# A change to a kernel

A Trainium2 kernel in Tile. Each change is traced through the code before it is run; then its result is given, and at the end why.

## The inputs

From the reference program:

~~~python
D_MODEL = 1024
BATCH = 1
SEQ = 256
DEPTH = 2
GRID_W = 64
CTX_LEN = 256
N_EVEN = (DEPTH + 1) // 2
N_ODD = DEPTH // 2
MOD_CHUNKS = 6
DN_HEADS = 4
DN_DK = 128
DN_DV = 128
DN_SHORT_CONV = 5
DN_CHUNK = 64
QK_W = DN_HEADS * DN_DK
V_W = DN_HEADS * DN_DV
QKV_W = 2 * QK_W + V_W
AB_W = 2 * 2 * DN_HEADS
Z_W = V_W
DN_W = V_W
FN_GROUPS = 4
FN_GROUP_W = 128
FN_W = FN_GROUPS * FN_GROUP_W
HYB_IN_W = QKV_W + AB_W + Z_W + FN_W
MIX_W = DN_W + FN_W
CONF_D = D_MODEL
CONF_K = 31
MOE_EXPERTS = 32
MOE_GROUPS = 8
EXPERTS_PER_GROUP = MOE_EXPERTS // MOE_GROUPS
MOE_GROUP_SCORE_K = 2
MOE_TOP_K = 2
MOE_FF = 512
NORM_EPS = 1e-6
POS_BASE = 10000.0
kernel_name = 'hybrid_deltanet_fnet_conformer_moe_dit'
_drawn_inputs = setup_inputs
def setup_inputs(seed: int = 0) -> dict:
    key = jax.random.key(seed)
    ks = jax.random.split(key, 28)
    f32 = jnp.float32
    d = D_MODEL
    def nrm(k, shape, scale):
        return jax.random.normal(k, shape, f32) * scale
    dt = jnp.exp(jax.random.uniform(ks[11], (N_EVEN, 2, DN_HEADS), f32, math.log(1e-3), math.log(1e-1)))
    return {
        'x': nrm(ks[0], (BATCH, SEQ, d), 1.0),
        'c': nrm(ks[1], (BATCH, d), 1.0),
        'ctx': nrm(ks[2], (BATCH, CTX_LEN, d), 1.0),
        'c_ctx': nrm(ks[3], (d,), 1.0),
        'ada_w': nrm(ks[4], (DEPTH, d, MOD_CHUNKS * d), 0.5 * d ** -0.5),
        'ada_b': nrm(ks[5], (DEPTH, MOD_CHUNKS * d), 0.02),
        'norm1_g': 1.0 + nrm(ks[6], (DEPTH, d), 0.05),
        'norm2_g': 1.0 + nrm(ks[7], (DEPTH, d), 0.05),
        'hyb_w_in': nrm(ks[8], (N_EVEN, d, HYB_IN_W), d ** -0.5),
        'dn_conv_w': nrm(ks[9], (N_EVEN, DN_SHORT_CONV, QKV_W), DN_SHORT_CONV ** -0.5),
        'dn_a_log': jnp.log(jax.random.uniform(ks[10], (N_EVEN, 2, DN_HEADS), f32, 1.0, 16.0)),
        'dn_dt_bias': dt + jnp.log(-jnp.expm1(-dt)),
        'dn_onorm_g': 1.0 + nrm(ks[12], (N_EVEN, DN_DV), 0.05),
        'hyb_w_out': nrm(ks[13], (N_EVEN, MIX_W, d), MIX_W ** -0.5),
        'conf_w1': nrm(ks[14], (N_ODD, d, 2 * CONF_D), d ** -0.5),
        'conf_b1': nrm(ks[15], (N_ODD, 2 * CONF_D), 0.02),
        'conf_dw_w': nrm(ks[16], (N_ODD, CONF_K, CONF_D), CONF_K ** -0.5),
        'conf_dw_b': nrm(ks[17], (N_ODD, CONF_D), 0.02),
        'conf_ln_g': 1.0 + nrm(ks[18], (N_ODD, CONF_D), 0.05),
        'conf_ln_b': nrm(ks[19], (N_ODD, CONF_D), 0.02),
        'conf_w2': nrm(ks[20], (N_ODD, CONF_D, d), CONF_D ** -0.5),
        'conf_b2': nrm(ks[21], (N_ODD, d), 0.02),
        'router_w': nrm(ks[22], (d, MOE_EXPERTS), d ** -0.5),
        'router_bias': nrm(ks[23], (MOE_EXPERTS,), 0.01),
        'moe_w_gate': nrm(ks[24], (DEPTH, MOE_EXPERTS, d, MOE_FF), d ** -0.5),
        'moe_w_up': nrm(ks[25], (DEPTH, MOE_EXPERTS, d, MOE_FF), d ** -0.5),
        'moe_w_down': nrm(ks[26], (DEPTH, MOE_EXPERTS, MOE_FF, d), MOE_FF ** -0.5),
        'final_g': 1.0 + nrm(ks[27], (d,), 0.05),
    }
def setup_inputs(seed=0):
    import zlib
    import numpy as np
    out = dict(_drawn_inputs(seed))
    spreads = {}
    factors = {'ctx': 2.998,
     'c_ctx': 4.466,
     'dn_onorm_g': 4.13,
     'conf_b1': 8.0,
     'conf_dw_b': 8.0,
     'conf_ln_g': 6.789,
     'conf_ln_b': 8.0,
     'conf_b2': 8.0}
    for name, (base, spread) in spreads.items():
        noise = np.random.default_rng([zlib.crc32(name.encode()), seed]).standard_normal(out[name].shape)
        drawn = base * np.exp(spread * noise) if base else spread * noise
        out[name] = jnp.asarray(drawn.astype(out[name].dtype))
    for name, factor in factors.items():
        out[name] = (out[name] * factor).astype(out[name].dtype)
    return out
~~~

## The kernel

This version passes the check below. Parts that the changes do not touch are left out, as marked.

~~~python
import math
from contextlib import ExitStack
import numpy as np
import concourse.bass as bass
import concourse.tile as tile
from concourse import mybir
F32 = mybir.dt.float32
I32 = mybir.dt.int32
AF = mybir.ActivationFunctionType
ALU = mybir.AluOpType
PSUM = bass.MemoryType.PSUM
RIGHT = "right"
ADA_LAT = 2.6
ADA_PRIO = 8
NRA = 2
PE_TILES, ACT_TILES = (7,), (0, 2, 4)
ORDER = (0, 1, 3, 2, 5, 4, 6, 7)
NR1, NRX, NR2 = 3, 3, 9
P = 128
D = 1024
KT = 8
T = 256
NH = 4
EPS = 1e-6
QSCALE = 128.0 ** -0.5
CONST_COLS = {}
MIX_COLS = {}
COL_COLS = {}
ROW_COLS = {}
def _layout(table, items):
    off = 0
    for name, n in items:
        table[name] = (off, off + n)
        off += n
    return off
LEVELS = (8, 16)
N_CM = _layout(CONST_COLS, [
    ("ident", 128), ("ones", 128), ("tlt", 128), ("slot", 128), ("fold", 128), ("sel2", 8), ("selab", 32),
    ("rank_l", 16), ("iota8", 8), ("pr", 16), ("pc", 256),
])
N_CX = _layout(MIX_COLS, [
    ("lhs_d", 256), ("rg_m", 128), ("cum", 256), ("half", 256), ("strict", 128), ("incl", 128),
    ("lev", 64 * len(LEVELS)), ("bd8", 64), ("blk8", 128), ("d8", 8), ("bd4", 4),
    ("cs", 512), ("ss", 512), ("cw", 128), ("sw", 128),
])
N_COL = _layout(COL_COLS, [
    ("ada_b", 96), ("n1", 16), ("n2", 16), ("cw", 60), ("b1", 16), ("dww", 248), ("dwb", 8),
    ("lng", 8), ("lnb", 8), ("b2", 8), ("fin", 8),
])
N_ROW = _layout(ROW_COLS, [("rb", 32), ("alog", 8), ("dtb", 8), ("on", 128)])
def _consts():
    cm = np.zeros((P, N_CM), np.float32)
    cx = np.zeros((P, N_CX), np.float32)
    def put(name, a):
        c, tab = (cm, CONST_COLS) if name in CONST_COLS else (cx, MIX_COLS)
        lo, hi = tab[name]
        c[:, lo:hi] = np.asarray(a, np.float32).reshape(P, hi - lo)
    i = np.arange(P)
    r, q = i[:, None], i[None, :]
    same = (r // 64) == (q // 64)
    lt, gt, le, ge = (same & (r < q)), (same & (r > q)), (same & (r <= q)), (same & (r >= q))
    def two(f, b):
        return np.stack([f, b], 1)
    def chunk(m):
        out = np.zeros((P, 64), bool)
        out[:64] = m[:64, :64]
        out[64:] = m[64:, 64:]
        return out
    put("ident", np.eye(P))
    put("lhs_d", two(gt, lt))
    put("rg_m", two(chunk(le), chunk(ge)))
    put("cum", two(le, ge))
    put("half", two(np.broadcast_to(r < 64, (P, P)), np.broadcast_to(r >= 64, (P, P))))
    put("strict", two(chunk(lt), chunk(gt)))
    put("incl", two(chunk(le), chunk(ge)) * QSCALE)
    a, b = (i % 32)[:, None], np.arange(32)[None, :]
    lev = []
    for s in LEVELS:
        low = ((a // (2 * s)) == (b // (2 * s))) & ((a // s) % 2 == 1) & ((b // s) % 2 == 0)
        up = ((a // (2 * s)) == (b // (2 * s))) & ((a // s) % 2 == 0) & ((b // s) % 2 == 1)
        lev.append(two(low, up))
    put("lev", np.stack(lev, 1))
    put("bd8", ((i % 64)[:, None] // 8) == (np.arange(64)[None] // 8))
    put("blk8", (r // 8) == (q // 8))
    put("d8", (i % 8)[:, None] == np.arange(8)[None])
    put("bd4", ((i % 32)[:, None] // 8) == np.arange(4)[None])
    put("tlt", r < q)
    put("ones", np.ones((P, P)))
    s2 = np.zeros((P, 8))
    sab = np.zeros((P, 32))
    for j in range(4):
        for m in range(8):
            s2[32 * j + m, m] = 1
        for m in range(32):
            sab[32 * j + m, m] = 1
    put("sel2", s2)
    put("selab", sab)
    t = np.arange(T)
# ... lines 99 to 111 left out
    def axis(n):
        an = np.arange(n, dtype=np.float32)[:, None] * omega[None, :]
        return np.concatenate([np.sin(an), np.cos(an)], -1)
# ... lines 115 to 117 left out
class Ring:
    def __init__(self, nc, plan):
        self.nc = nc
        self.plan = plan
        self.at = {}
        self.issued = 0
        self.queue = {}
        self.free = []
        self.once = []
    def add(self, tiles, once=()):
        self.free = list(tiles) + self.free + list(once)
        self.once = self.once + list(once)
        self.pump()
    def pump(self):
        while self.issued < len(self.plan):
            kind, src = self.plan[self.issued]
            if kind is None:
                self.nc.sync.dma_start(*src)
                self.issued += 1
                continue
            if not self.free:
                return
            t = self.free.pop(0)
# ... lines 141 to 146 left out
    def can(self, kind, n):
        return len(self.queue.get(kind, ())) >= n
    def take(self, n, kind="w"):
        q = self.queue[kind]
        ids, self.queue[kind] = q[:n], q[n:]
        assert len(ids) == n
        return ids, [self.at[j] for j in ids]
    def done(self, ids):
        for i in ids:
            t = self.at.pop(i)
            if not any(t is o for o in self.once):
                self.free.append(t)
        self.pump()
    def state(self):
        return dict(self.at), self.issued, {k: list(v) for k, v in self.queue.items()}, list(self.free)
    def restore(self, st):
        self.at, self.issued, self.queue, self.free = dict(st[0]), st[1], {k: list(v) for k, v in st[2].items()}, list(st[3])
class Streams:
    def __init__(self):
        self.t = 0.0
        self.s = []
    def add(self, gen, prio, ready=None):
        self.s.append([self.t if ready is None else ready, prio, len(self.s), gen])
    def run(self):
        while self.s:
            can = [x for x in self.s if x[0] <= self.t]
            if not can:
                self.t = min(x[0] for x in self.s)
                continue
# ... lines 176 to 183 left out
def build(nc, tc, A, ctx, dbg=None):
    dbg = dbg or {}
    ve, se, ge, te = nc.vector, nc.scalar, nc.gpsimd, nc.tensor
    cst = ctx.enter_context(tc.tile_pool(name="cst", bufs=1))
    cm = cst.tile([P, N_CM], F32, name="cm")
    col = cst.tile([P, N_COL], F32, name="col")
    row = cst.tile([P, N_ROW], F32, name="row")
    xT = cst.tile([P, KT, T], F32, name="xT")
    cv = cst.tile([P, KT, 2], F32, name="cv")
    rw = cst.tile([P, KT, 32], F32, name="rw")
    mods = cst.tile([P, 2, 48], F32, name="mods")
    modc = cst.tile([P, 16], F32, name="modc")
    eps = cst.tile([P, 1], F32, name="eps")
    sil = cst.tile([P, KT, 62], F32, name="sil")
    cx = None
    def C(name, r=None, **kw):
        if name in CONST_COLS:
            lo, hi = CONST_COLS[name]
            v = cm[:, lo:hi]
        else:
            lo, hi = MIX_COLS[name]
            v = cx[:, lo:hi]
        return v.rearrange(r, **kw) if r else v
    def CC(name):
        lo, hi = COL_COLS[name]
        return col[:, lo:hi]
    def RR(name):
        lo, hi = ROW_COLS[name]
        return row[:, lo:hi]
# ... lines 213 to 222 left out
    def blk(ap, j):
        b = ap[:, 512 * j:512 * (j + 1)].rearrange("(k p) f -> p k f", p=P)
        return [b[:, 0:4], b[:, 4:8]]
    def rsqrt_bc(out, ps, scale):
        se.activation(out, ps, AF.Ln, bias=eps, scale=scale)
        se.activation(out, out, AF.Exp, scale=-0.5)
    def rsqrt_newton(y, x, t):
        ve.tensor_scalar(y.bitcast(I32), x.bitcast(I32), -0.5, float(0x5f3759df), op0=ALU.mult, op1=ALU.add)
        for _ in range(4):
            ve.tensor_tensor(t, y, y, op=ALU.mult)
            ve.scalar_tensor_tensor(t, t, -0.5, x, op0=ALU.mult, op1=ALU.mult)
            ve.scalar_tensor_tensor(y, t, 1.5, y, op0=ALU.add, op1=ALU.mult)
    def MOD(l, i):
        return mods[:, l, 8 * i:8 * i + 8]
    def wblk():
        ids, (a, b) = ring.take(2)
        va = a.rearrange("p (k f) -> p k f", k=4)
        vb = b.rearrange("p (k f) -> p k f", k=4)
        return ids, lambda k, lo, hi: (va if k < 4 else vb)[:, k % 4, lo:hi]
    def slots(name, n):
        pool = ctx.enter_context(tc.tile_pool(name=name, bufs=1, side=RIGHT, reuse_waits="tile"))
        return [pool.tile([P, 2048], F32, name=f"{name}_{i}") for i in range(n)]
    def expert_plan(l, e):
        out = []
        for w in (A["gate"], A["up"]):
            v = w[l, e].rearrange("(p k) f -> p (k f)", p=P)
            out += [v[:, 0:2048], v[:, 2048:4096]]
        for h in range(2):
            out.append(A["down"][l, e, 256 * h:256 * h + 256].rearrange("(k p) d -> p k d", p=P))
        return out
    with ExitStack() as c0:
        ma = c0.enter_context(tc.tile_pool(name="ma", bufs=1))
        h2 = c0.enter_context(tc.tile_pool(name="h2", bufs=2))
        pps = c0.enter_context(tc.tile_pool(name="pps", bufs=1, space=PSUM))
        cx = ma.tile([P, N_CX], F32, name="cx")
        wab = ma.tile([P, KT, 32], F32, name="wab")
        ge.memset(wab, 0.0)
        wi = A["hyb_w_in"]
        sbc = ma.tile([P, D], F32, name="sbc")
        plan = []
        def add(kind, units):
            plan.extend((kind, u) for u in units)
        def blk2(ap, j):
            return [ap[:, 512 * j + 256 * u:512 * j + 256 * u + 256].rearrange("(k p) f -> p k f", p=P) for u in range(2)]
        for j in range(4):
            add("w", blk(A["ada_a"], j))
        add(None, [(sbc, A["cbc"]), (row, A["row"]), (wab[:, :, 0:16], wi[:, 1536:1552].rearrange("(k p) f -> p k f", p=P))])
        add("w", blk2(wi, 1))
        add(None, [(cx, A["cx"]), (rw, A["rw"])])
        wf = blk2(wi[:, 2064:], 0) + blk2(wi[:, 1552:], 0)
        for i, u in enumerate(blk2(wi, 2) + blk2(wi, 0)):
            add("w", [u])
            add("f", [wf[i]])
        wo = [blk(A["hyb_w_out"], j) for j in range(2)]
        add("w", [wo[0][1], wo[1][1], wo[0][0], wo[1][0]])
        for e in range(32):
            add("w", expert_plan(0, e))
        for j in range(2):
            add("w", blk(A["conf_w1"], j) + blk(A["conf_w1"], j + 2))
        for j in range(2):
            add("w", blk(A["conf_w2"], j))
        for e in range(32):
            add("w", expert_plan(1, e))
        ring = Ring(nc, plan)
        at = slots("rc", NRA)
        aring = Ring(nc, [("a", A["ada_t"][128 * j:128 * j + 128]) for j in range(80)])
        S = Streams()
        kT = ma.tile([P, NH, 512], F32, name="kT")
        qT = ma.tile([P, NH, 256], F32, name="qT")
        vtm = ma.tile([P, NH, 4, 128], F32, name="vtm")
        ftm = ma.tile([P, 2, 512], F32, name="ftm")
        ztm = ma.tile([P, 2, 512], F32, name="ztm")
        onum = ma.tile([P, 2, 512], F32, name="onum")
        mix = ma.tile([P, KT, 256], F32, name="mix")
        ktm = ma.tile([P, NH, 4, 128], F32, name="ktm")
        Ub = [ma.tile([P, 8, 64], F32, name=f"Ub{i}") for i in range(NH)]
        for i in range(NH):
            ge.memset(Ub[i], 0.0)
        gt_ = ma.tile([P, 4, 8], F32, name="gt_")
        bt_ = ma.tile([P, 4, 8], F32, name="bt_")
        quad = ma.tile([P, 4, 4, 8], F32, name="quad")
        cds = ma.tile([P, 2, 4, 8], F32, name="cds")
        sc4 = ma.tile([P, 4, NH, 8], F32, name="sc4")
        bp, necg, btl, qecg = (sc4[:, i] for i in range(4))
        btlm = ma.tile([P, NH, 8, 2], F32, name="btlm")
        kss4, kn4, kt4 = (ma.tile([P, NH, 4], F32, name=n) for n in ("kss4", "kn4", "kt4"))
        nqs = ma.tile([P, NH, 4], F32, name="nqs")
        q.dma_start(vtm.rearrange("p a b c -> p (a b c)").rearrange("p (k t) -> p k t", k=KT), A["ctxin"])
        ring.add(slots("ra", NR1), [v.rearrange("p a b -> p (a b)") for v in (kT, mix)])
        dec4 = [ma.tile([P, 2, 4, 64], F32, name=f"dec{i}") for i in range(2)]
        dec4 += [mix[:, 2 * i:2 * i + 2].rearrange("p d (t c) -> p d t c", t=4) for i in range(2)]
        ready = set()
        def ada_first(pool):
            pa = pps.tile([P, 512], F32, name="pa", tag="ada")
            for bi in range(4):
                for r in range(2):
                    ids, (w,) = ring.take(1)
                    w = w.rearrange("p (k f) -> p k f", k=4)
                    for g in range(4):
                        te.matmul(pa[32 * g:32 * g + 32, :], sil[:, 4 * r + g, 30 - 2 * bi:62 - 2 * bi], w[:, g],
                                  start=(bi == 0 and r == 0), stop=(bi == 3 and r == 1))
                    ring.done(ids)
                    yield 1.0, 1.9
            sb = pool.tile([P, 512], F32, name="adasb", tag="rstd", bufs=1)
            se.copy(sb, pa)
            pm = pps.tile([P, 512], F32, name="pm", tag="ada")
            for i in range(4):
                te.matmul(pm[:, 8 * i:8 * i + 8], sb[:, 128 * i:128 * i + 128], C("sel2"), start=True, stop=True)
            bias = CC("ada_b")[:, 0:16].rearrange("p (b i) -> p b i", i=4)
            src = pm[:, 0:32].rearrange("p (i b m) -> p b i m", i=4, m=2)
            ve.tensor_tensor(mods[:, 0, 0:16].rearrange("p (b i) -> p b i", i=4), src[:, :, :, 0], bias, op=ALU.add)
            ve.tensor_tensor(modc[:, 0:16].rearrange("p (b i) -> p b i", i=4), src[:, :, :, 1], bias, op=ALU.add)
            yield 1.2, 0.5
        def ada_rest():
            se.activation(sbc, sbc, AF.Silu)
            aring.add([t[:, o:o + 1024] for t in at for o in (0, 1024)])
            for n in range(80):
                l, j = (0, 16 + n) if n < 32 else (1, n - 32)
                ids, (w,) = aring.take(1, "a")
                if n % 3 == 2:
                    ge.tensor_tensor(w, w, sbc, op=ALU.mult)
                    se.activation(w, w, AF.Copy, accum_out=mods[:, l, j:j + 1])
                else:
                    ve.scalar_tensor_tensor(w, w, 1.0, sbc, op0=ALU.mult, op1=ALU.mult, accum_out=mods[:, l, j:j + 1])
                aring.done(ids)
                if n == 7:
                    ve.tensor_tensor(mods[:, 0, 16:24], mods[:, 0, 16:24], CC("ada_b")[:, 16:24], op=ALU.add)
                yield 0.0, ADA_LAT
            ring.add(at)
            ve.tensor_tensor(mods[:, 0, 24:48], mods[:, 0, 24:48], CC("ada_b")[:, 24:48], op=ALU.add)
            ve.tensor_tensor(mods[:, 1], mods[:, 1], CC("ada_b")[:, 48:96], op=ALU.add)
        lev = C("lev", "p (l d c) -> p l d c", l=len(LEVELS), d=2)
        rgm = C("rg_m", "p (d c) -> p d c", d=2)
        stm = C("strict", "p (d c) -> p d c", d=2)
        icm = C("incl", "p (d c) -> p d c", d=2)
        def bt4(m, n=4):
            return m.unsqueeze(2).to_broadcast([m.shape[0], 2, n, m.shape[-1]])
        def hps(name):
            return pps.tile([P, 512], F32, name=name, tag="hd", bufs=4)
        def head(hd):
            dh = [slice(4 * d + hd, 4 * d + hd + 1) for d in range(2)]
            kz = ktm[:, hd]
            sq = h2.tile([P, 512], F32, name="sqk", tag="T", bufs=1)
            se.activation(sq, kT[:, hd], AF.Square)
            yield 0.0, 0.8
            pt = hps("ptk")
            for tt in range(4):
                te.transpose(pt[:, 128 * tt:128 * tt + 128], kT[:, hd, 128 * tt:128 * tt + 128], ident)
            se.copy(kz, pt.rearrange("p (a b) -> p a b", a=4))
            pn = hps("pn")
            for tt in range(4):
                te.matmul(pn[:, tt:tt + 1], sq[:, 128 * tt:128 * tt + 128], ones[:, 0:1], start=True, stop=True)
            kss, kn = kss4[:, hd], kn4[:, hd]
            ve.tensor_scalar(kss, pn[:, 0:4], EPS, None, op0=ALU.add)
            rsqrt_newton(kn, kss, kt4[:, hd])
            ve.tensor_tensor(kss, kss, kn, op=ALU.mult)
            ve.tensor_tensor(kn, kn, kn, op=ALU.mult)
            ready.add(("kn", hd))
            qh = quad[:, :, :, hd::4]
            for i in (0, 2):
                ve.tensor_tensor(qh[:, i], qh[:, i], kn.unsqueeze(2).to_broadcast([P, 4, 2]), op=ALU.mult)
            for hf in range(2):
                rs = slice(64 * hf, 64 * hf + 64)
                ve.tensor_copy(sc4[rs, :, hd, hf::2], qh[rs, :, :, 0])
                for tp in range(2):
                    s0_ = 2 * (1 - tp) + (1 - hf)
                    ve.tensor_copy(sc4[rs, :, hd, s0_:s0_ + 5:4], qh[rs, :, tp::2, 1])
            half = C("half", "p (d c) -> p d c", d=2)
            for e in range(2):
                for d in range(2):
                    ve.tensor_scalar(btlm[:, hd, e::2, d], btl[:, hd, e::2], half[:, e ^ d, 0:1], None, op0=ALU.mult)
            pk = hps("pk")
            pkv = pk.rearrange("p (t c) -> p t c", t=4)
            for tt in range(4):
                te.matmul(pkv[:, tt], kT[:, hd, 128 * tt:128 * tt + 128], kT[:, hd, 128 * tt:128 * tt + 128], start=True, stop=True)
            dec = dec4[hd]
            AT = h2.tile([P, 2, 4, 64], F32, name="AT", tag="B")
            bv = qh[:, 0].rearrange("p t d -> p d t")
            ge.tensor_tensor(AT, bv.unsqueeze(3).to_broadcast([P, 2, 4, 64]), bt4(stm), op=ALU.mult)
            ge.tensor_tensor(AT, dec, AT, op=ALU.mult)
            dI = h2.tile([P, 2, 2, 64], F32, name="dI", tag=f"D{hd}", bufs=1)
            ge.tensor_tensor(dI, dec[:, :, 2:4], bt4(icm, 2), op=ALU.mult)
            for hf in range(2):
                rs = slice(64 * hf, 64 * hf + 64)
                ve.tensor_tensor(AT[rs], pkv[rs, :, rs].unsqueeze(1).to_broadcast([64, 2, 4, 64]), AT[rs], op=ALU.mult)
            A8 = AT.rearrange("p d t c -> p (d t) c")
            tmp = h2.tile([P, 8, 64], F32, name="tmp", tag="T", bufs=1)
            ge.tensor_tensor(tmp, A8, C("bd8").unsqueeze(1).to_broadcast([P, 8, 64]), op=ALU.mult)
            cmp_ = h2.tile([P, 8, 8], F32, name="cmp_", tag="G")
            ve.tensor_reduce(cmp_, tmp.rearrange("p s (b c) -> p s c b", b=8), axis=mybir.AxisListType.X, op=ALU.add)
            ve.tensor_tensor(cmp_, C("d8").unsqueeze(1).to_broadcast([P, 8, 8]), cmp_, op=ALU.subtract)
            R = h2.tile([P, 8, 8, 8], F32, name="R", tag="A")
            ge.tensor_tensor(R, cmp_.unsqueeze(2).to_broadcast([P, 8, 8, 8]),
                             C("d8").unsqueeze(1).unsqueeze(3).to_broadcast([P, 8, 8, 8]), op=ALU.mult)
            yield 1.8, 9.0
            pA = hps("pA")
            te.matmul(pA, C("blk8"), R.rearrange("p s j c -> p (s j c)"), start=True, stop=True)
            pAv = pA.rearrange("p (d t j c) -> p d t j c", d=2, t=4, j=8)
            U8 = h2.tile([P, 2, 4, 8], F32, name="U8", tag="H")
            ve.tensor_copy(U8.rearrange("p d t c -> p (d t) c"), C("d8").unsqueeze(1).to_broadcast([P, 8, 8]))
            sub = h2.tile([P, 2, 4, 8], F32, name="sub", tag="I")
            for i in range(1, 8):
                for d in range(2):
                    c = i if d == 0 else 7 - i
                    js = slice(0, c + 1) if d == 0 else slice(c, 8)
                    ve.tensor_tensor(sub[:, d, :, js], pAv[:, d, :, js, c], U8[:, d, :, js], op=ALU.mult)
                    ve.tensor_reduce(U8[:, d, :, c], sub[:, d, :, js], axis=mybir.AxisListType.X, op=ALU.add)
            Uc = h2.tile([P, 8, 32], F32, name="Uc", tag="J")
            Tc = h2.tile([P, 8, 32], F32, name="Tc", tag="K")
            Vc = h2.tile([P, 8, 32], F32, name="Vc", tag="L")
            ve.tensor_tensor(Uc.rearrange("p s (b c) -> p s b c", b=4),
                             U8.rearrange("p d t c -> p (d t) c").unsqueeze(2).to_broadcast([P, 8, 4, 8]),
# ... lines 435 to 457 left out
            def pair(s, hf):
                b0, b1 = 2 * hf, 2 * hf + 1
                return (b0, b1) if s < 4 else (b1, b0)
            U = Ub[hd]
# ... lines 462 to 489 left out
            if hd + 2 < NH:
                S.add(head(hd + 2), hd + 2)
            while ("v", hd) not in ready:
                yield 0.0, 0.5
            St = None
            for st in range(8):
# ... lines 496 to 500 left out
                if st == 4:
                    while ("q", hd) not in ready:
                        yield 0.0, 0.5
                    ve.tensor_tensor(qecg[:, hd, 4:8], qecg[:, hd, 4:8], nqs[:, hd], op=ALU.mult)
# ... lines 505 to 508 left out
                    Pm = h2.tile([P, 2, 2, 64], F32, name="Pm", tag=f"N{hd}", bufs=1)
# ... lines 510 to 512 left out
                r_ = h2.tile([P, 128], F32, name="r_", tag=f"r{hd}", bufs=1)
# ... lines 514 to 526 left out
                vn = h2.tile([P, 128], F32, name="vn", tag=f"vn{hd}", bufs=1)
                vt2 = h2.tile([P, 2, 128], F32, name="vt2", tag=f"vt{hd}", bufs=1)
# ... lines 529 to 535 left out
                if st < 7:
                    pS = hps("pS")
                    Sn = h2.tile([P, 2, 128], F32, name="Sn", tag=f"S{hd}")
# ... lines 539 to 546 left out
                if isx:
# ... lines 548 to 552 left out
                    o2 = h2.tile([P, 128], F32, name="o2", tag=f"o{hd}", bufs=1)
# ... lines 554 to 559 left out
                yield (1.2 if isx else 0.6), 0.75
            ready.add(("o", hd))
        def wide_b(pj, h):
            def wnext_f():
                while not ring.can("f", 1):
                    yield 0.0, 1.0
                ids, (w,) = ring.take(1, "f")
                return ids, w.rearrange("p (k f) -> p k f", k=KT)
            for dst, fn in ((ftm, AF.Copy), (ztm, AF.Silu)):
                for u in range(2):
                    ids, w = yield from wnext_f()
                    pp = pps.tile([P, 512], F32, name="pp", tag="wide")
# ... lines 572 to 581 left out
            for g in range(4):
                pf = pps.tile([P, 512], F32, name="pf", tag="wide")
# ... lines 584 to 586 left out
                gf = pj.tile([P, 512], F32, name="gf", tag="sq")
                se.copy(gf, pf)
                yield 1.8, 0.6
                pf2 = pps.tile([P, 512], F32, name="pf2", tag="wide")
# ... lines 591 to 593 left out
                yield 0.9, 0.0
            ready.add("wide")
            yield 0.0, 0.0
        def bulk():
            c9 = ExitStack()
            pj = c9.enter_context(tc.tile_pool(name="pj", bufs=2))
# ... lines 600 to 608 left out
            ps = pps.tile([P, 512], F32, name="ssq", tag="bulk", bufs=2)
            for k in range(KT):
                sq = pj.tile([P, 512], F32, name="sq", tag="sq")
# ... lines 612 to 614 left out
            rstd = pj.tile([P, 512], F32, name="rstd", tag="rstd", bufs=1)
            rsqrt_bc(rstd, ps, 1.0 / D)
            h = pj.tile([P, KT, 512], F32, name="h", bufs=1)
# ... lines 618 to 621 left out
            yield from ada_first(pj)
            S.add(ada_rest(), ADA_PRIO)
            acol = ma.tile([P, 2, 8], F32, name="acol")
            n1 = CC("n1")
# ... lines 626 to 634 left out
            pab = pps.tile([P, 512], F32, name="pab", tag="bulk", bufs=2)
# ... lines 636 to 639 left out
            abs_ = pj.tile([P, 512], F32, name="abs_", tag="rstd", bufs=1)
            se.copy(abs_, pab)
            yield 2.0, 0.0
            def gates_a():
                pab2 = pps.tile([P, 512], F32, name="pab2", tag="ada")
                for tt in range(4):
                    te.matmul(pab2[:, 16 * tt:16 * tt + 16], abs_[:, 128 * tt:128 * tt + 128], C("selab")[:, 0:16], start=True, stop=True)
                ab = ma.tile([P, 4, 16], F32, name="ab")
                ve.tensor_copy(ab, pab2[:, 0:64].rearrange("p (a b) -> p a b", a=4))
                ea = ma.tile([P, 8], F32, name="ea")
                sp = ma.tile([P, 4, 8], F32, name="sp")
                sp2 = ma.tile([P, 4, 8], F32, name="sp2")
# ... lines 652 to 661 left out
            def gates_b():
                gps = pps.tile([P, 512], F32, name="gps", tag="ada")
# ... lines 664 to 671 left out
                ecum = ma.tile([P, 2, 4, 8], F32, name="ecum")
# ... lines 673 to 680 left out
            def decays():
                for hd in range(NH):
                    gv = gt_.rearrange("p t (d h) -> p d t h", d=2)[:, :, :, hd]
                    rg = h2.tile([P, 2, 4, 64], F32, name="rg", tag="A")
                    ge.tensor_tensor(rg, gv.unsqueeze(3).to_broadcast([P, 2, 4, 64]), bt4(rgm), op=ALU.mult)
                    pd = hps("pd")
                    for d in range(2):
                        te.matmul(pd[:, 256 * d:256 * d + 256], C("lhs_d")[:, 128 * d:128 * d + 128], rg[:, d], start=True, stop=True)
                    se.activation(dec4[hd], pd.rearrange("p (d t c) -> p d t c", d=2, t=4), AF.Exp)
            def conv(dst, ps_, tile_i, nseg):
                w5 = CC("cw").rearrange("p (j m) -> p j m", j=5)[:, :, tile_i]
                d3 = dst.rearrange("p (s t) -> p s t", s=nseg)
                p3 = ps_.rearrange("p (s t) -> p s t", s=nseg)
                se.activation(d3, p3, AF.Copy, scale=w5[:, 2:3])
                for j in (0, 1, 3, 4):
                    o = j - 2
                    a, b = max(0, -o), 256 - max(0, o)
                    ve.scalar_tensor_tensor(d3[:, :, a:b], p3[:, :, a + o:b + o], w5[:, j:j + 1], d3[:, :, a:b], op0=ALU.mult, op1=ALU.add)
            def v_out(hd, vT):
                pt = pps.tile([P, 512], F32, name="ptv", tag="bulk", bufs=2)
                for tt in range(4):
                    te.transpose(pt[:, 128 * tt:128 * tt + 128], vT[:, 128 * tt:128 * tt + 128], ident)
                while ("kn", hd) not in ready:
                    yield 0.0, 0.5
                ve.tensor_tensor(vtm[:, hd], pt.rearrange("p (a b) -> p a b", a=4), kss4[:, hd].unsqueeze(2).to_broadcast([P, 4, 128]), op=ALU.mult)
                ready.add(("v", hd))
                yield 0.9, 0.0
            def wnext(kind="w"):
                while not ring.can(kind, 1):
                    yield 0.0, 1.0
                ids, (w,) = ring.take(1, kind)
                return ids, w.rearrange("p (k f) -> p k f", k=KT)
            def proj_head(w, hd, n):
                pp = pps.tile([P, 512], F32, name="pp", tag="bulk", bufs=2)
                o = 128 * (hd % 2)
                for k in range(KT):
                    te.matmul(pp[:, 0:n], w[:, k, o:o + 128], h[:, k, 512 - n:512], start=k == 0, stop=k == KT - 1)
                return pp
# ... lines 719 to 735 left out
            for hd in range(NH):
                if hd % 2 == 0:
                    ids, w = yield from wnext()
                pp = proj_head(w, hd, 512)
                if hd % 2 == 1:
                    ring.done(ids)
                vT = pj.tile([P, 512], F32, name="vT", tag="vT")
                conv(vT, pp, 8 + hd, 2)
                se.activation(vT, vT, AF.Silu)
                yield 7.0, 0.0
                if late:
                    yield from v_out(*late)
                late = (hd, vT)
            for hd in range(NH):
                if hd % 2 == 0:
                    ids, w = yield from wnext()
                pp = proj_head(w, hd, 256)
                if hd % 2 == 1:
                    ring.done(ids)
                conv(qT[:, hd], pp[:, 0:256], hd, 1)
                se.activation(qT[:, hd], qT[:, hd], AF.Silu)
                yield 3.5, 0.0
                if hd == 0:
                    yield from v_out(*late)
            pn = pps.tile([P, 512], F32, name="pnq", tag="ada")
            for hd in range(NH):
                sq = pj.tile([P, 512], F32, name="sqq", tag="sq")
                se.activation(sq[:, 0:256], qT[:, hd], AF.Square)
                for tt in range(2):
                    te.matmul(pn[:, 2 * hd + tt:2 * hd + tt + 1], sq[:, 128 * tt:128 * tt + 128], ones[:, 0:1], start=True, stop=True)
            qss, qn, qt = (ma.tile([P, NH, 2], F32, name=n) for n in ("qss", "qn", "qt"))
            ve.tensor_scalar(qss, pn[:, 0:8].rearrange("p (h t) -> p h t", h=NH), EPS, None, op0=ALU.add)
            rsqrt_newton(qn, qss, qt)
            for hf in range(2):
                rs = slice(64 * hf, 64 * hf + 64)
                ve.tensor_copy(nqs[rs, :, hf::2], qn[rs])
                for tt in range(2):
                    o = 3 - hf - 2 * tt
                    ve.tensor_copy(nqs[rs, :, o:o + 1], qn[rs, :, tt:tt + 1])
            for hd in range(NH):
                ready.add(("q", hd))
            yield 1.0, 3.0
            while "wide" not in ready:
                yield 0.0, 1.0
            c9.close()
            ring.add(slots("rx", NRX))
            po = [pps.tile([P, 512], F32, name=f"po{i}", tag="bulk", bufs=2) for i in range(2)]
            po += [pps.tile([P, 512], F32, name=f"po_{t}", tag=t) for t in ("wide", "ada")]
            def out_k(kt, ws):
                first, last = kt == 4, kt == NH - 1
                for kk in range(KT):
                    w = ws[kk // 4].rearrange("p (k f) -> p k f", k=4)[:, kt % 4, 128 * (kk % 4):128 * (kk % 4) + 128]
                    te.matmul(po[kk // 2][:, 256 * (kk % 2):256 * (kk % 2) + 256], w, mix[:, kt, :],
                              start=first and kk % 2 == 0, stop=last, skip_group_check=True)
            while not ring.can("w", 2):
                yield 0.0, 1.0
            ids, ws = ring.take(2)
            for kt in range(4, 8):
                out_k(kt, ws)
                yield 3.5, 0.0
            ring.done(ids)
            while not ring.can("w", 2):
                yield 0.0, 1.0
            ids, ws = ring.take(2)
            ssq, osc, ost = (ma.tile([P, NH, 2], F32, name=n) for n in ("ssq_o", "osc", "ost"))
            for hd in range(NH):
                while ("o", hd) not in ready:
                    yield 0.0, 0.5
                for tt in range(2):
                    osq = h2.tile([P, 128], F32, name="osq", tag=f"r{hd}", bufs=1)
                    se.activation(osq, onum[:, tt, 128 * hd:128 * hd + 128], AF.Square, accum_out=ssq[:, hd, tt:tt + 1])
                ve.tensor_scalar(ssq[:, hd], ssq[:, hd], 1.0 / 128, EPS, op0=ALU.mult, op1=ALU.add)
                rsqrt_newton(osc[:, hd], ssq[:, hd], ost[:, hd])
                for tt in range(2):
                    o_ = onum[:, tt, 128 * hd:128 * hd + 128]
                    ve.scalar_tensor_tensor(o_, o_, osc[:, hd, tt:tt + 1], ztm[:, tt, 128 * hd:128 * hd + 128], op0=ALU.mult, op1=ALU.mult)
                yield 0.0, 2.5
                pt = hps("pto")
                for tt in range(2):
                    te.transpose(pt[:, 128 * tt:128 * tt + 128], onum[:, tt, 128 * hd:128 * hd + 128], ident)
                se.copy(mix[:, hd, :], pt[:, 0:256])
                yield 0.1, 0.5
                out_k(hd, ws)
                yield 3.5, 0.0
            ring.done(ids)
            for kk in range(KT):
                ve.scalar_tensor_tensor(xT[:, kk, :], po[kk // 2][:, 256 * (kk % 2):256 * (kk % 2) + 256], MOD(0, 2)[:, kk:kk + 1], xT[:, kk, :], op0=ALU.mult, op1=ALU.add)
            yield 0.0, 0.0
        S.add(bulk(), 9)
        S.run()
    if "x1" in dbg:
        q.dma_start(A["x1"], xT)
        return
    ring.add(slots("rb", NR2))
    def moe(l):
        with ExitStack() as c1:
            mp = c1.enter_context(tc.tile_pool(name=f"mp{l}", bufs=1))
            pg = c1.enter_context(tc.tile_pool(name=f"pg{l}", bufs=2, space=PSUM))
            ttok = mp.tile([P, 2, D], F32, name="ttok")
            code = mp.tile([P, 2, 8], F32, name="code")
            comb = mp.tile([P, 2, 4], F32, name="comb")
            cnt = mp.tile([1, 8], I32, name="cnt")
            with ExitStack() as c2:
                rt = c2.enter_context(tc.tile_pool(name=f"rt{l}", bufs=1))
                r2 = c2.enter_context(tc.tile_pool(name=f"r2{l}", bufs=2))
                tT = rt.tile([P, KT, 256], F32, name="tT")
                ps = pg.tile([P, 512], F32, name="mss", tag="tr")
                for k in range(KT):
                    sq = r2.tile([P, 256], F32, name="msq")
                    se.activation(sq, xT[:, k, :], AF.Square)
                    te.matmul(ps[:, 0:256], ones, sq, start=k == 0, stop=k == KT - 1)
                rstd = rt.tile([P, 256], F32, name="mrs")
                rsqrt_bc(rstd, ps[:, 0:256], 1.0 / D)
                a2 = rt.tile([P, 8], F32, name="a2")
                ve.scalar_tensor_tensor(a2, MOD(l, 4), 1.0, CC("n2")[:, 8 * l:8 * l + 8], op0=ALU.add, op1=ALU.mult)
                for k in range(KT):
                    ve.scalar_tensor_tensor(tT[:, k], xT[:, k, :], a2[:, k:k + 1], rstd, op0=ALU.mult, op1=ALU.mult)
                    se.activation(tT[:, k], tT[:, k], AF.Identity, bias=MOD(l, 3)[:, k:k + 1])
                pl = pg.tile([P, 512], F32, name="pl", tag="tr")
                for r in range(2):
                    for g in range(4):
                        k = 2 * g + r
                        te.matmul(pl[32 * g:32 * g + 32, 0:256], rw[:, k, :], tT[:, k, :], start=r == 0, stop=r == 1)
                lsb = rt.tile([P, 256], F32, name="lsb")
                se.copy(lsb, pl[:, 0:256])
                pl2 = pg.tile([P, 512], F32, name="pl2", tag="tr")
                for tt in range(2):
                    te.matmul(pl2[:, 32 * tt:32 * tt + 32], lsb[:, 128 * tt:128 * tt + 128], C("selab"), start=True, stop=True)
                for tt in range(2):
                    for hk in range(2):
                        pt = pg.tile([P, 512], F32, name="ptt", tag="gu", bufs=4)
                        for k in range(4):
                            te.transpose(pt[:, 128 * k:128 * k + 128], tT[:, 4 * hk + k, 128 * tt:128 * tt + 128], ident)
                        dst = ttok[:, tt].rearrange("t (k p) -> t p k", k=8)[:, 64 * hk:64 * hk + 64, :]
                        se.copy(dst, pt.rearrange("t (p k) -> t p k", k=8))
                sc = rt.tile([P, 2, 32], F32, name="sc")
                sel = rt.tile([P, 2, 32], F32, name="sel")
                se.activation(sc, pl2[:, 0:64].rearrange("p (t e) -> p t e", t=2), AF.Sigmoid)
                ve.tensor_tensor(sel, sc, RR("rb").unsqueeze(1).to_broadcast([P, 2, 32]), op=ALU.add)
                e2 = sel.rearrange("p t (g a b) -> p (t g) a b", a=2, b=2)
                mx = rt.tile([P, 16, 2], F32, name="mx")
                mn = rt.tile([P, 16, 2], F32, name="mn")
                gs = rt.tile([P, 2, 8], F32, name="gs")
                t1 = rt.tile([P, 16], F32, name="t1")
                t2 = rt.tile([P, 16], F32, name="t2")
                ve.tensor_tensor(mx, e2[:, :, :, 0], e2[:, :, :, 1], op=ALU.max)
                ve.tensor_tensor(mn, e2[:, :, :, 0], e2[:, :, :, 1], op=ALU.min)
                ve.tensor_tensor(t1, mx[:, :, 0], mx[:, :, 1], op=ALU.min)
                ve.tensor_tensor(t2, mn[:, :, 0], mn[:, :, 1], op=ALU.max)
                ve.tensor_tensor(t1, t1, t2, op=ALU.max)
                ve.tensor_tensor(t2, mx[:, :, 0], mx[:, :, 1], op=ALU.max)
                gsv = gs.rearrange("p t g -> p (t g)")
                ve.tensor_tensor(gsv, t1, t2, op=ALU.add)
                gm = rt.tile([P, 2, 8], F32, name="gm")
                gx = rt.tile([P, 2], F32, name="gx")
                ve.tensor_reduce(gx, gs, axis=mybir.AxisListType.X, op=ALU.max)
                ve.tensor_tensor(gm, gs, gx.unsqueeze(2).to_broadcast([P, 2, 8]), op=ALU.is_equal)
                ve.scalar_tensor_tensor(gm, gm, -100.0, C("iota8").unsqueeze(1).to_broadcast([P, 2, 8]), op0=ALU.mult, op1=ALU.add)
                ve.tensor_reduce(gx, gm, axis=mybir.AxisListType.X, op=ALU.min)
                ve.tensor_tensor(gm, gm, gx.unsqueeze(2).to_broadcast([P, 2, 8]), op=ALU.is_equal)
                pr4 = rt.tile([P, 2, 4, 8], F32, name="pr4")
                s4 = rt.tile([P, 2, 4], F32, name="s4")
                w4 = rt.tile([P, 2, 4], F32, name="w4")
                for dst, src in ((s4, sel), (w4, sc)):
                    for tt in range(2):
                        ve.tensor_tensor(pr4[:, tt], src[:, tt].rearrange("p (g e) -> p e g", e=4),
                                         gm[:, tt].unsqueeze(1).to_broadcast([P, 4, 8]), op=ALU.mult)
                    ve.tensor_reduce(dst, pr4, axis=mybir.AxisListType.X, op=ALU.add)
                rk = rt.tile([P, 2, 4, 4], F32, name="rk")
                rk2 = rt.tile([P, 2, 4, 4], F32, name="rk2")
# ... lines 906 to 912 left out
                ch = rt.tile([P, 2, 4], F32, name="ch")
# ... lines 914 to 919 left out
                pr_ = pg.tile([P, 512], F32, name="pr_", tag="tr")
# ... lines 921 to 923 left out
                pc_ = pg.tile([P, 512], F32, name="pc_", tag="tr")
# ... lines 925 to 929 left out
            mq = c1.enter_context(tc.tile_pool(name=f"mq{l}", bufs=1, reuse_waits="tile"))
            m2 = c1.enter_context(tc.tile_pool(name=f"m2{l}", bufs=2, reuse_waits="tile"))
            slot = C("slot")
            g2 = MOD(l, 5)
            xgs = [mq.tile([P, KT, 128], F32, name=f"xg{i}") for i in range(2)]
            cws = [mq.tile([P, 4], F32, name=f"cw{i}") for i in range(2)]
            oTs = [mq.tile([P, 256], F32, name=f"oT{i}") for i in range(2)]
            xx = mq.tile([P, KT, 128], F32, name="xx")
            cx_ = mq.tile([P, 4], F32, name="cx_")
            ox = mq.tile([P, 256], F32, name="ox")
            yx = mq.tile([P, D], F32, name="yx")
            def place(g, base, xg, cw, oT):
                oh = m2.tile([P, 2, 128], F32, name="oh", tag="oh")
                for tt in range(2):
                    ve.tensor_scalar(oh[:, tt], slot, base, code[:, tt, g:g + 1], op0=ALU.add, op1=ALU.is_equal)
                po = pg.tile([P, 512], F32, name="po_", tag="tr")
# ... lines 946 to 951 left out
                for hk in range(2):
                    px = pg.tile([P, 512], F32, name="px_", tag="tr")
# ... lines 954 to 958 left out
            def gate_up(us, xg, n):
                if n == 64:
                    gu = pg.tile([P, 512], F32, name="gu", tag="gu", bufs=4)
                    outs = (gu[0:64], gu[64:128])
                else:
                    outs = [pg.tile([P, 512], F32, name="gu", tag="gu", bufs=4) for _ in range(2)]
                for k in range(KT):
                    for hf in range(2):
                        w = us[2 * hf + k // 4].rearrange("p (k f) -> p k f", k=4)[:, k % 4]
                        te.matmul(outs[hf], xg[:, k, 0:n], w, start=k == 0, stop=k == KT - 1)
                return outs
            def hidden(outs, cw, n):
                sg = m2.tile([P, 512], F32, name="sg", tag="sg")
                hid = m2.tile([P, 512], F32, name="hid", tag="hid", bufs=4)
                se.activation(sg[0:n], outs[0], AF.Silu)
                ve.scalar_tensor_tensor(hid[0:n], sg[0:n], cw[0:n], outs[1], op0=ALU.mult, op1=ALU.mult)
                return hid
            def down(us, hid, y, n, first, last):
                pt = pg.tile([P, 512], F32, name="pth", tag="tr")
                for k in range(4):
                    te.transpose(pt[:, n * k:n * k + n], hid[0:n, 128 * k:128 * k + 128], ident[0:n, 0:n])
                hT = m2.tile([P, 4, 128], F32, name="hT", tag="hT")
                ve.tensor_copy(hT[:, :, 0:n], pt[:, 0:4 * n].rearrange("p (k s) -> p k s", k=4))
                for k in range(4):
                    w = us[4 + k // 2].rearrange("p (k d) -> p k d", k=2)[:, k % 2]
                    for hf in range(2):
                        te.matmul(y[hf], hT[:, k, 0:n], w[:, 512 * hf:512 * hf + 512], start=first and k == 0, stop=last and k == 3)
            def scatter(ysb, oT, n):
                for k in range(KT):
                    if n == 64:
                        lo, c = 64 * (k // 4), 128 * (k % 4)
                    else:
                        lo, c = 0, 128 * k
                    if k % 2 == 0:
                        pso = pg.tile([P, 512], F32, name="pso", tag="tr")
                    o = 256 * (k % 2)
                    te.matmul(pso[:, o:o + 256], ysb[lo:lo + n, c:c + 128], oT[lo:lo + n, :], start=True, stop=True)
                    ve.scalar_tensor_tensor(xT[:, k, :], pso[:, o:o + 256], g2[:, k:k + 1], xT[:, k, :], op0=ALU.mult, op1=ALU.add)
            def prep(g):
                place(g, 0.0, xgs[g % 2], cws[g % 2], oTs[g % 2])
            def group(g, n, more):
                xg, cw, oT = xgs[g % 2], cws[g % 2], oTs[g % 2]
                if n == 64:
                    yp = pg.tile([P, 512], F32, name="yacc", tag="y")
                    y = (yp[0:64], yp[64:128])
                    dup = m2.tile([P, 256], F32, name="dup", tag="dup")
                    pd = pg.tile([P, 512], F32, name="pdup", tag="tr")
# ... lines 1006 to 1008 left out
                else:
                    y = [pg.tile([P, 512], F32, name="yacc", tag="y") for _ in range(2)]
                if more:
                    place(g, 128.0, xx, cx_, ox)
                def tail(j, ids, us, hid, hx):
                    down(us, hid, y, n, j == 0, j == 3)
                    if more:
                        yq = [pg.tile([P, 512], F32, name="yq", tag="gu", bufs=4) for _ in range(2)]
                        down(us, hx, yq, 128, True, True)
                        for hf in range(2):
                            o = yx[:, 512 * hf:512 * hf + 512]
                            if j == 0:
                                ve.tensor_copy(o, yq[hf])
                            else:
                                ve.tensor_tensor(o, o, yq[hf], op=ALU.add)
                    ring.done(ids[4:])
# ... lines 1025 to 1036 left out
                ysb = m2.tile([P, D], F32, name="ysb", tag="ysb", bufs=1)
# ... lines 1038 to 1062 left out
    with ExitStack() as c3:
        wk1 = c3.enter_context(tc.tile_pool(name="wk1", bufs=1))
        s1 = c3.enter_context(tc.tile_pool(name="s1", bufs=2))
        pc = c3.enter_context(tc.tile_pool(name="pc", bufs=4, space=PSUM))
        ps = pc.tile([P, 512], F32, name="css", tag="acc", bufs=2)
        for k in range(KT):
            sq = s1.tile([P, 256], F32, name="csq")
            se.activation(sq, xT[:, k, :], AF.Square)
            te.matmul(ps[:, 0:256], ones, sq, start=k == 0, stop=k == KT - 1)
        rstd = wk1.tile([P, 256], F32, name="crs")
        rsqrt_bc(rstd, ps[:, 0:256], 1.0 / D)
        a1 = wk1.tile([P, 8], F32, name="a1")
        ve.scalar_tensor_tensor(a1, MOD(1, 1), 1.0, CC("n1")[:, 8:16], op0=ALU.add, op1=ALU.mult)
        h1 = wk1.tile([P, KT, 256], F32, name="h1")
# ... lines 1077 to 1079 left out
        yv = wk1.tile([P, KT, 256], F32, name="yv")
        pm_ = pc.tile([P, 512], F32, name="pm_", tag="st", bufs=1)
        dww = CC("dww").rearrange("p (j m) -> p j m", j=31)
        b1 = CC("b1")
        us = [wk1.tile([P, 286], F32, name=f"u{kt}") for kt in range(KT)]
# ... lines 1085 to 1087 left out
        for jb in range(2):
            vid, wv = wblk()
            gid, wg = wblk()
            for i in range(4):
                kt = 4 * jb + i
                pu = pc.tile([P, 512], F32, name="pu1", tag="pu")
# ... lines 1094 to 1096 left out
                sg = s1.tile([P, 256], F32, name="sg1")
# ... lines 1098 to 1101 left out
        for kt in PE_TILES + tuple(k for k in range(KT) if k not in PE_TILES):
            u, b0 = us[kt], CC("dwb")[:, kt:kt + 1]
            if kt in PE_TILES:
                pu = pc.tile([P, 512], F32, name="pcv", tag="pu")
                for j in range(31):
                    if j % 8 == 0:
                        n = min(8, 31 - j)
                        diag = s1.tile([P, 8, 128], F32, name="diag")
# ... lines 1110 to 1113 left out
            elif kt in ACT_TILES:
                acc = s1.tile([P, 2, 256], F32, name="acc", bufs=1)
                for j in range(0, 31, 2):
                    n = min(2, 31 - j)
                    tp = acc if j == 0 else s1.tile([P, 2, 256], F32, name="tap", bufs=3)
# ... lines 1119 to 1133 left out
        mean = wk1.tile([P, 256], F32, name="mean")
        se.activation(mean, pm_[:, 0:256], AF.Copy, scale=1.0 / D)
        ps2 = pc.tile([P, 512], F32, name="cvar", tag="acc", bufs=2)
        for k in range(KT):
            ve.tensor_tensor(yv[:, k], yv[:, k], mean, op=ALU.subtract)
            sq = s1.tile([P, 256], F32, name="csq")
            se.activation(sq, yv[:, k], AF.Square)
            te.matmul(ps2[:, 0:256], ones, sq, start=k == 0, stop=k == KT - 1)
        rs2 = wk1.tile([P, 256], F32, name="rs2")
# ... lines 1143 to 1146 left out
        gb = wk1.tile([P, 8], F32, name="gb")
        ve.tensor_tensor(gb, CC("b2"), MOD(1, 2), op=ALU.mult)
        for jb in range(2):
            ids, w = wblk()
            for i in range(4):
                kk = 4 * jb + i
                pu = pc.tile([P, 512], F32, name="pu1", tag="pu")
# ... lines 1154 to 1165 left out
    with ExitStack() as c4:
        s4_ = c4.enter_context(tc.tile_pool(name="s4_", bufs=2))
        pf_ = c4.enter_context(tc.tile_pool(name="pf_", bufs=1, space=PSUM))
        ps = pf_.tile([P, 512], F32, name="fss")
        for k in range(KT):
            sq = s4_.tile([P, 256], F32, name="fsq")
            se.activation(sq, xT[:, k, :], AF.Square)
            te.matmul(ps[:, 0:256], ones, sq, start=k == 0, stop=k == KT - 1)
        rstd = s4_.tile([P, 256], F32, name="frs", bufs=1)
# ... lines 1175 to 1180 left out
    def cmj(v):
        v = np.asarray(v, f)
        return v.reshape(v.shape[0], -1, P).transpose(2, 0, 1).reshape(P, -1)
# ... lines 1184 to 1212 left out
def kernel(**inputs):
# ... lines 1214 to 1217 left out
    A = {n: nc.dram_tensor(n, a.shape, mybir.dt.from_np(a.dtype), kind="ExternalInput").ap() for n, a in arrays.items()}
    A["y"] = nc.dram_tensor("y", (P, KT, T), F32, kind="ExternalOutput").ap()
# ... lines 1220 to 1226 left out
~~~

## The check

Each version is built for the chip and then run in the instruction-level simulator with its race detector on. The run must end, and the outputs must be finite and agree with the reference within bounds. A version can fail by a data race, a semaphore race, a deadlock, NaN or inf, wrong values, a read of memory that it has not written, or a refusal by the build. The simulator fills memory that was never written with NaN and refuses most reads of bytes that still belong to an earlier tile. Tile gives a tile its slot at its first write; tiles of one tag take their slots in the order in which the code first writes them, while other ready work may be reordered; a deadlock over slots is found when the kernel is built.

## Change 1, to the kernel above

~~~diff
--- before.py
+++ after.py
@@ -10,8 +10,8 @@
 ALU = mybir.AluOpType
 PSUM = bass.MemoryType.PSUM
 RIGHT = "right"
-ADA_LAT = 2.6
-ADA_PRIO = 8
+ADA_LAT = 3.5
+ADA_PRIO = 20
 NRA = 2
 PE_TILES, ACT_TILES = (7,), (0, 2, 4)
 ORDER = (0, 1, 3, 2, 5, 4, 6, 7)
@@ -347,6 +347,7 @@
                 aring.done(ids)
                 if n == 7:
                     ve.tensor_tensor(mods[:, 0, 16:24], mods[:, 0, 16:24], CC("ada_b")[:, 16:24], op=ALU.add)
+                    ready.add("g1")
                 yield 0.0, ADA_LAT
             ring.add(at)
             ve.tensor_tensor(mods[:, 0, 24:48], mods[:, 0, 24:48], CC("ada_b")[:, 24:48], op=ALU.add)
@@ -818,6 +819,8 @@
                 out_k(hd, ws)
                 yield 3.5, 0.0
             ring.done(ids)
+            while "g1" not in ready:
+                yield 0.0, 1.0
             for kk in range(KT):
                 ve.scalar_tensor_tensor(xT[:, kk, :], po[kk // 2][:, 256 * (kk % 2):256 * (kk % 2) + 256], MOD(0, 2)[:, kk:kk + 1], xT[:, kk, :], op0=ALU.mult, op1=ALU.add)
             yield 0.0, 0.0
~~~

### Trace

1. Hunks in order.
 - `ADA_LAT` goes from 2.6 to 3.5 and `ADA_PRIO` from 8 to 20. These are build-time numbers for `Streams`; they move where `ada_rest` is traced relative to other generators.
 - `ada_rest` gains `ready.add("g1")` after the bias add on `mods[:, 0, 16:24]` at n == 7.
 - `bulk` gains a `while "g1" not in ready` loop before the final update of `xT`. No tile, tag, bank or shape changes.

2. Does "g1" mean that the gate is complete? For n < 32, `l, j = (0, 16 + n)`: n = 0 writes column 16, n = 4 column 20, n = 7 column 23. `MOD(0, 2)` is `mods[:, 0, 16:24]`, exactly these eight columns. The bias add is traced before `ready.add("g1")`, so all writes precede the read in the trace. Tile then tracks the read-after-write from GpSimd, ScalarE or VectorE. Columns 0:16 come from `ada_first`, which `yield from` finishes before `S.add(ada_rest(), ADA_PRIO)`.

3. Is the name legal in both generators? `ready = set()` precedes both closures, and the string does not collide with "wide" or the tuples ("kn", hd), ("v", hd), ("q", hd), ("o", hd).

4. Can the new loop spin for ever at build? Part of `run` is left out. The printed part keeps looping `while self.s` and advances `self.t` when nothing is ready. At this point bulk has seen "wide" and all four ("o", hd), so heads and wide work are finished or have only an ending left. Each spin yields `0.0, 1.0`, as the wait on "wide" does. On the reading that the second number delays readiness, bulk is not ready at the current time and `ada_rest` is. Even if starved until then, it needs eight trips, about 28 units at 3.5 each. It waits on no set entry and no `ring.can`, so no cycle exists with bulk.

5. Does `ada_rest` depend on something bulk holds? `aring.add` supplies 2 tiles × 2 halves = 4 slots of 1024 columns. Trip 0 takes slot 0, computes, then `aring.done` frees it and pumps load 4. Trip 40 has the same pattern; trip 79 takes the last of 80 loads. `take` always finds one queued because each done refills. `sbc` comes from the main ring's `None` entry after eight "w" units. With five slots initially (three `ra`, `kT`, `mix`), freeing units during `ada_first` carries the pump past it before the Silu is traced. The fill line of `pump` is left out, but take, done and the printed head show this count.

6. Could later return of `at` starve the main ring? `ring.add(at)` comes after trip 79, perhaps now after bulk. Before c9 closes, three `ra` slots serve the interleaved w and f units. Every f of the projections precedes the `wo` units in `plan`, and wide work frees f units independently of bulk's w units. Suppose w, f, w fill the slots: each consumer has one it can take, and each done frees a slot for the next in order. After all projection w units are consumed, remaining f units are ahead of or beside at most three queued `wo` units; none sits behind a `wo`. Then `rx` adds three, and each output take needs only two. So `at` is not needed for progress.

7. Is reuse of `at` safe when late? All 80 chunks are done before `ring.add(at)`, so expert loads into those tiles are traced after the last readers, and Tile orders them. `ada_rest` allocates no pool tile and no PSUM, so the order of first writes under tags "ada", "bulk", "hd" gains nothing from it. Moving its DMAs on the sync queue keeps each after the earlier traced accesses that it conflicts with; these data dependencies point backwards in trace order, leaving no cycle among them.

8. Are the other modulation columns ready for later readers? The adds for 24:48 and layer 1 follow the 80 trips. `S.run()` returns only when no stream remains, so `moe` reads `MOD(0, 3)`, `MOD(0, 4)`, `MOD(0, 5)` after them. `sbc` in `ma` stays open until c0 exits, which is after `S.run()`.

9. Weighing: no value, operand or engine form changes, and no space grows. The riskiest access is the gate read in the final `xT` update, now that `ada_rest` may lag far behind bulk; `while "g1" not in ready` closes it. The residual doubt is the unseen selection rule in `run`. The forecast is a pass.

Verdict before the run: it passes the check (chance of passing: 91 in 100).

### Result

The version passed the check.

## Why change 1 passed

A near version read memory that it had not written, or went out of bounds:

~~~text
RuntimeError: Attempt to read data for sbuf tensor mods_64 (id: 12) accessed memory that's uninitialized
~~~

From that version to this one:

~~~diff
--- before.py
+++ after.py
@@ -348,4 +348,5 @@
                 if n == 7:
                     ve.tensor_tensor(mods[:, 0, 16:24], mods[:, 0, 16:24], CC("ada_b")[:, 16:24], op=ALU.add)
+                    ready.add("g1")
                 yield 0.0, ADA_LAT
             ring.add(at)
@@ -819,4 +820,6 @@
                 yield 3.5, 0.0
             ring.done(ids)
+            while "g1" not in ready:
+                yield 0.0, 1.0
             for kk in range(KT):
                 ve.scalar_tensor_tensor(xT[:, kk, :], po[kk // 2][:, 256 * (kk % 2):256 * (kk % 2) + 256], MOD(0, 2)[:, kk:kk + 1], xT[:, kk, :], op0=ALU.mult, op1=ALU.add)
~~~

The place that could break is the gate read in `bulk`: the final loop multiplies by `MOD(0, 2)[:, kk:kk + 1]`, which is `mods[:, 0, 16:24]`. Those eight columns are written by `ada_rest` at n = 0 to 7 through `accum_out=mods[:, l, j:j + 1]` with `l, j = (0, 16 + n)`, then biased at n == 7. The rule, from the code and the message together, is that a read must be traced after its write; Tile makes dependencies from accesses already traced.

With `ADA_LAT` at 3.5 and `ADA_PRIO` at 20, the trace order of the two generators is no longer favourable by timing. `ready.add("g1")` stands after the bias add, and `while "g1" not in ready` stands before the loop, so all eight writes and the bias are traced first.

The near version differs only by lacking those two additions. Its message names an uninitialized read of `mods_64`. The message does not name the reading instruction, but the added loop holds back only the gate read in `bulk` among the reads of `mods`, and with it the version passed. In the kernel before the change, 2.6 and 8 put the writes early enough; nothing else in the printed lines ordered them.

On a chip. No chip run of this version is shown, and a pass in the simulator leaves that open.

The trace in hindsight. The forecast was right. Step 2 decided it: columns 16 to 23 are written at n = 0 to 7, biased, then marked, and step 9 names the loop that holds the read back.
Step 5 holds in "Trip 40 has the same pattern", as 40 % 3 is 1 and the VectorE branch runs, like trip 0.
Step 2 is wrong to name GpSimd among the writers: `ge.tensor_tensor(w, w, sbc, op=ALU.mult)` writes only `w`, and the columns of `mods` are written by ScalarE and VectorE. Step 4's 28 units count one latency too many, as the flag is added before the eighth yield: seven latencies of 3.5 are 24.5. Neither slip touches the verdict. Steps 4 to 6 rested on left-out lines of `run`, `pump` and `wide_b`; step 4 also on a reading of what the second yielded number does. The result settles those doubts: the added loop ended, both rings kept moving, and the late return of `at` starved nothing.

To carry over. When build-time priorities or latencies of interleaved generators change, check for each tile written in one and read in another that something holds back the read until the last write it needs is traced: an explicit flag set after that write, or the order in which the generators are started or finished.
